# A change to a kernel

A Trainium2 kernel in Tile for eight cores. Each change is traced through the code before it is run; then its result is given, and at the end why.

## The inputs

From the reference program:

~~~python
D_MODEL = 1024
BATCH = 1
SEQ = 2048
DEPTH = 1
CHUNK = 64
Q_BLOCK = 2 * CHUNK
CONV_WIDTH = 31
D_CONV = D_MODEL // 2
SB_HEADS = 8
SB_HEAD_DIM = 64
D_SB = SB_HEADS * SB_HEAD_DIM
EPS = 1e-6
IN_SIZES = (2 * D_CONV, D_CONV, D_SB, D_SB, D_SB, D_SB, D_MODEL, D_MODEL)
D_IN = sum(IN_SIZES)
IN_SPLITS = tuple(int(i) for i in np.cumsum(IN_SIZES)[:-1])
kernel_name = "hybrid_conformer_conv_stickbreaking_gated"
_drawn_inputs = setup_float32
def setup_float32(seed: int = 0) -> dict:
    key = jax.random.key(0)
    ks = jax.random.split(key, 16)
    f32 = jnp.float32
    x = jax.random.normal(ks[0], (BATCH, SEQ, D_MODEL), f32)
    c = jax.random.normal(ks[1], (BATCH, D_MODEL), f32)
    w_ada = jax.random.normal(ks[2], (DEPTH, D_MODEL, 3 * D_MODEL), f32) * (0.1 * D_MODEL ** -0.5)
    b_small = 0.02 * jax.random.normal(ks[3], (DEPTH, 3 * D_MODEL), f32)
    b_ada = b_small + jnp.concatenate(
        [jnp.zeros((DEPTH, 2 * D_MODEL), f32), jnp.ones((DEPTH, D_MODEL), f32)], axis=-1)
    norm_g = 1.0 + 0.02 * jax.random.normal(ks[4], (DEPTH, D_MODEL), f32)
    w_in = jax.random.normal(ks[5], (DEPTH, D_MODEL, D_IN), f32) * D_MODEL ** -0.5
    q_gain = 1.0 + 0.02 * jax.random.normal(ks[6], (DEPTH, SB_HEAD_DIM), f32)
    k_gain = 1.0 + 0.02 * jax.random.normal(ks[7], (DEPTH, SB_HEAD_DIM), f32)
    w_dw = jax.random.normal(ks[8], (DEPTH, CONV_WIDTH, D_CONV), f32) * CONV_WIDTH ** -0.5
    b_dw = 0.02 * jax.random.normal(ks[9], (DEPTH, D_CONV), f32)
    ln_g = 1.0 + 0.02 * jax.random.normal(ks[10], (DEPTH, D_CONV), f32)
    ln_b = 0.02 * jax.random.normal(ks[11], (DEPTH, D_CONV), f32)
    w_conv_out = jax.random.normal(ks[12], (DEPTH, D_CONV, D_MODEL), f32) * D_CONV ** -0.5
    w_sb_out = jax.random.normal(ks[13], (DEPTH, D_SB, D_MODEL), f32) * D_SB ** -0.5
    w_out = jax.random.normal(ks[14], (DEPTH, D_MODEL, D_MODEL), f32) * D_MODEL ** -0.5
    return {"x": x, "c": c, "w_ada": w_ada, "b_ada": b_ada, "norm_g": norm_g, "w_in": w_in,
            "q_gain": q_gain, "k_gain": k_gain, "w_dw": w_dw, "b_dw": b_dw, "ln_g": ln_g,
            "ln_b": ln_b, "w_conv_out": w_conv_out, "w_sb_out": w_sb_out, "w_out": w_out}
def setup_float32(seed=0):
    import zlib
    import numpy as np
    out = dict(_drawn_inputs(seed))
    spreads = {}
    factors = {'norm_g': 6.537, 'q_gain': 8.0, 'k_gain': 8.0, 'b_dw': 7.866, 'ln_g': 8.0, 'ln_b': 8.0}
    for name, (base, spread) in spreads.items():
        noise = np.random.default_rng([zlib.crc32(name.encode()), seed]).standard_normal(out[name].shape)
        drawn = base * np.exp(spread * noise) if base else spread * noise
        out[name] = __import__('jax').numpy.asarray(drawn.astype(out[name].dtype))
    for name, factor in factors.items():
        out[name] = (out[name] * factor).astype(out[name].dtype)
    return out
def setup_inputs():
    return {k: jnp.asarray(v).astype(jnp.bfloat16) for k, v in setup_float32(0).items()}
~~~

## The kernel

This version passes the check below.

~~~python
import numpy as np
import ml_dtypes
from contextlib import ExitStack
import concourse.bass as bass
import concourse.tile as tile
from concourse import mybir
from concourse.replica_groups import get_cc_xor_peer_info
BF = mybir.dt.bfloat16
F32 = mybir.dt.float32
ACTF = mybir.ActivationFunctionType
ALU = mybir.AluOpType
AX = mybir.AxisListType
EPS = 1e-6
NC = 8
GROUPS = [list(range(NC))]
def input_shard_spec():
    cores = ("core_a", "core_b", "hbm")
    return {
        "w_ada": (None, None, cores),
        "b_ada": (None, cores),
    }
def _consts():
    eye = np.eye(128, dtype=np.float32)
    rev = eye[::-1].copy()
    a = np.arange(128)
    mask = np.where(a[None, :] > a[:, None], 0.0, -30000.0).astype(np.float32)
    ones = np.full((128, 128), 1.0 / 512, np.float32)
    return np.concatenate([eye, rev, mask, ones], axis=1).astype(ml_dtypes.bfloat16)
def kernel(tc, ins, outs):
    nc = tc.nc
    with ExitStack() as es:
        es.enter_context(tc.manual_schedule())
        _body(tc, nc, es, ins, outs[0])
def _body(tc, nc, es, ins, out):
    PE, ACT, DVE, POOL, SP = nc.tensor, nc.scalar, nc.vector, nc.gpsimd, nc.sync
    x32 = ins["x"][0].rearrange("(n h) d -> n h d", h=32)
    x128 = ins["x"][0].rearrange("(n h) d -> n h d", h=128)
    w_in = ins["w_in"][0].rearrange("(k p) n -> p k n", p=128)
    consts = nc.inline_tensor(_consts(), name="kconsts")
    eyef = nc.inline_tensor(np.eye(24, dtype=np.float32), name="keyef")
    flags = np.ones((NC, 128, 1), np.float32)
    flags[0] = 0.0
    flagt = nc.inline_tensor(flags, name="kflags")
    pw = es.enter_context(tc.sbuf_pool(name="pw", bufs=1))
    mm = es.enter_context(tc.psum_pool(name="mm", bufs=2))
    pa = es.enter_context(tc.sbuf_pool(name="pa", bufs=1))
    early = tc.sbuf_pool(name="early", bufs=1)
    pe_ = early.__enter__()
    p1 = tc.psum_pool(name="p1", bufs=1)
    pp = p1.__enter__()
    def load(dst, src, n=512):
        for c in range(0, src.shape[-1], n):
            SP.dma_start(out=dst[:, c : c + n], in_=src[:, c : c + n])
    cc = pe_.tile([128, 8], BF, name="cc")
    ACT.dma_start(out=cc[:], in_=ins["c"][0].rearrange("(p k) -> p k", k=8))
    wada = pe_.tile([128, 8, 384], BF, name="wada", tag="ws")
    wa = ins["w_ada"][0].rearrange("(p k) n -> p k n", k=8)
    for h in range(2):
        ACT.dma_start(out=wada[:, 4 * h : 4 * h + 4, :], in_=wa[:, 4 * h : 4 * h + 4, :])
    bada = pe_.tile([1, 384], BF, name="bada")
    POOL.dma_start(out=bada[:], in_=ins["b_ada"][:, :])
    kc = pw.tile([128, 512], BF, name="kc")
    POOL.dma_start(out=kc[:], in_=consts[:, :])
    eye = kc[:, 0:128]
    rev = kc[:, 128:256]
    maskb = kc[:, 256:384]
    on512 = kc[:, 384:512]
    ng = pe_.tile([8, 128], BF, name="ng")
    POOL.dma_start(out=ng[:], in_=ins["norm_g"][0].rearrange("(a b) -> a b", b=128))
    ef = pw.tile([24, 24], F32, name="ef")
    POOL.dma_start(out=ef[:], in_=eyef[:, :])
    wdwr = pe_.tile([31, 512], BF, name="wdwr")
    POOL.dma_start(out=wdwr[:], in_=ins["w_dw"][0])
    rows = pe_.tile([14, 128], BF, name="rows")
    POOL.dma_start(out=rows[12:13, 0:64], in_=ins["q_gain"][:, :])
    POOL.dma_start(out=rows[13:14, 0:64], in_=ins["k_gain"][:, :])
    pid = SP.partition_id()
    xt = pw.tile([128, 2, 1024], BF, name="xt")
    SP.dma_start(out=xt[:, 0, :], in_=x128[bass.ds(pid, 1), :, :].rearrange("a p d -> (a p) d"))
    SP.dma_start(out=xt[:, 1, :], in_=x128[bass.ds(pid + 8, 1), :, :].rearrange("a p d -> (a p) d"))
    wqkv = pw.tile([128, 8, 1536], BF, name="wqkv", tag="slotm")
    for k in range(2):
        load(wqkv[:, k, 0:1024], w_in[:, k, 1536:2560])
    epst = pw.tile([128, 1], F32, name="epst")
    DVE.memset(epst[:], EPS)
    mhalf = pw.tile([128, 1], F32, name="mhalf")
    DVE.memset(mhalf[:], -0.5)
    zero = pw.tile([128, 1], F32, name="zero")
    DVE.memset(zero[:], 0.0)
    idle = pw.tile([128, 128], BF, name="idle")
    DVE.memset(idle[:], 0.0)
    def keep_warm(n):
        ps = mm.tile([128, 512], F32, name="warm_ps", tag="mm")
        for i in range(n):
            PE.matmul(ps[:], lhsT=idle[:], rhs=idle[:].unsqueeze(1).broadcast_to([128, 4, 128]), start=i == 0, stop=i == n - 1)
    keep_warm(8)
    ss = pe_.tile([128, 3], F32, name="ss")
    DVE.memset(ss[:], 1024.0)
    csg = pe_.tile([128, 8], F32, name="csg")
    ACT.activation(csg[:], cc[:], ACTF.Sigmoid)
    warm = pe_.tile([128, 1], F32, name="warm")
    ACT.activation(warm[:], epst[:], ACTF.Sqrt)
    cact = pe_.tile([128, 8], BF, name="cact")
    DVE.tensor_mul(cact[:], csg[:], cc[:])
    mod_ps = mm.tile([1, 384], F32, name="mod_ps", tag="mm")
    for k in range(8):
        PE.matmul(mod_ps[:], lhsT=cact[:, k : k + 1], rhs=wada[:, k, :], start=k == 0, stop=k == 7)
    modr = pe_.tile([1, 384], F32, name="modr")
    DVE.tensor_add(modr[:], mod_ps[:], bada[:])
    keep_warm(11)
    mod24 = pw.tile([24, 128], F32, name="mod24")
    with tc.collective(replica_groups=GROUPS, shared_outs=[mod24[:]], sems=1) as col:
        (sem,) = col.sems
        inc = col.remote_dma_broadcast_einops(
            mod24[:],
            modr[:].rearrange("o (j e) -> o j e", e=128),
            remote_sem=sem,
            repeat="R o j e -> S (R j o) e",
        )
        col.wait_inc(sem, inc, acquire=[mod24[:]])
    DVE.tensor_copy(wqkv[0:1, 2:8, 0:1].rearrange("p k o -> p (k o)"), modr[0:1, 0:6])
    for k in range(2, 8):
        load(wqkv[:, k, 0:1024], w_in[:, k, 1536:2560])
    xh = pe_.tile([64, 1024], BF, name="xh")
    SP.dma_start(
        out=xh[0:32, :], in_=x32[bass.ds((pid * 4 + 63) % 64, 1), :, :].rearrange("a p d -> (a p) d")
    )
    SP.dma_start(out=xh[32:64, :], in_=x32[bass.ds(pid * 4 + 31, 1), :, :].rearrange("a p d -> (a p) d"))
    flag = pw.tile([128, 1], F32, name="flag")
    SP.dma_start(out=flag[:], in_=flagt[bass.ds(pid, 1), :, :].rearrange("a p d -> (a p) d"))
    for k in range(8):
        load(wqkv[:, k, 1024:1536], w_in[:, k, 2560:3072])
    wglu = pw.tile([128, 8, 1024], BF, name="wglu", tag="slotg")
    for k in range(8):
        load(wglu[:, k, :], w_in[:, k, 0:1024])
    wgab = pw.tile([128, 8, 1024], BF, name="wgab", tag="sloth")
    wga = wgab[:, :, 0:512]
    wgb = wgab[:, :, 512:1024]
    for k in range(8):
        load(wga[:, k, :], w_in[:, k, 1024:1536])
    for k in range(8):
        load(wgb[:, k, :], w_in[:, k, 3072:3584])
    rcv = pw.tile([128, 8, 4, 128], BF, name="rcv")
    sq = pe_.tile([128, 1024], BF, name="sq")
    rs0 = pe_.tile([128, 3], F32, name="rs0")
    rs = pe_.tile([128, 3], F32, name="rs")
    dhi = pe_.tile([128, 3, 128], BF, name="dhi")
    dlo = pe_.tile([128, 3, 128], BF, name="dlo")
    def scale_diag(a):
        ACT.activation(rs0[:, a : a + 1], ss[:, a : a + 1], ACTF.Sqrt, scale=1.0 / 1024, bias=epst[:])
        DVE.reciprocal(rs[:, a : a + 1], rs0[:, a : a + 1])
        DVE.tensor_scalar(dhi[:, a, :], eye, rs[:, a : a + 1], None, op0=ALU.mult)
        DVE.scalar_tensor_tensor(dlo[:, a, :], eye, rs[:, a : a + 1], dhi[:, a, :], op0=ALU.mult, op1=ALU.subtract)
    sq2 = pe_.tile([128, 1024], BF, name="sq2")
    ACT.activation(sq[:], xt[:, 0, :], ACTF.Square, accum_out=ss[:, 0:1])
    DVE.scalar_tensor_tensor(
        sq2[:], xt[:, 1, :], 1.0, xt[:, 1, :], op0=ALU.mult, op1=ALU.mult, accum_out=ss[:, 1:2]
    )
    scale_diag(0)
    scale_diag(1)
    POOL.dma_start(out=rows[12:13, 64:128], in_=ins["q_gain"][:, :])
    POOL.dma_start(out=rows[13:14, 64:128], in_=ins["k_gain"][:, :])
    POOL.dma_start(out=rows[0:4, :], in_=ins["b_dw"][0].rearrange("(a b) -> a b", b=128))
    POOL.dma_start(out=rows[4:8, :], in_=ins["ln_g"][0].rearrange("(a b) -> a b", b=128))
    POOL.dma_start(out=rows[8:12, :], in_=ins["ln_b"][0].rearrange("(a b) -> a b", b=128))
    POOL.memset(rcv[64:128], 0.0)
    gps = mm.tile([128, 8], BF, name="gps", tag="mm")
    PE.transpose(gps[:], ng[:], eye[0:8, 0:8])
    ngc = pw.tile([128, 8], F32, name="ngc")
    DVE.tensor_copy(ngc[:], gps[:])
    hT = pw.tile([128, 8, 320], BF, name="hT")
    xps = [pp.tile([128, 2, 256], F32, name="xp", tag="x", bufs=4) for _ in range(4)]
    for q in range(4):
        for i in range(2):
            j = 2 * q + i
            for a in range(2):
                o_ = xps[q][:, i, 128 * a : 128 * a + 128]
                lw = xt[:, a, 128 * j : 128 * j + 128]
                PE.matmul(o_, lhsT=lw, rhs=dhi[:, a, :], start=True, stop=False)
                PE.matmul(o_, lhsT=lw, rhs=dlo[:, a, :], start=False, stop=True)
    mps = mm.tile([128, 24], F32, name="mps", tag="mm")
    PE.transpose(mps[:], mod24[:], ef[:])
    keep_warm(4)
    gs = pw.tile([128, 8], F32, name="gs")
    shf = pw.tile([128, 8], F32, name="shf")
    DVE.scalar_tensor_tensor(gs[:], mps[:, 8:16], 1.0, ngc[:], op0=ALU.add, op1=ALU.mult)
    DVE.tensor_copy(shf[:], mps[:, 0:8])
    def modulate(eng, o_, i_, j):
        if eng is DVE:
            DVE.tensor_scalar(o_, i_, gs[:, j : j + 1], shf[:, j : j + 1], op0=ALU.mult, op1=ALU.add)
        else:
            ACT.activation(o_, i_, ACTF.Identity, bias=shf[:, j : j + 1], scale=gs[:, j : j + 1])
    for j in (0, 2, 1, 3, 4, 6, 5, 7):
        modulate(
            (DVE, ACT)[j // 2 % 2],
            hT[:, j, :].rearrange("p (a c) -> p a c", a=2)[:, :, 32:160],
            xps[j // 2][:, j % 2, :].rearrange("p (a c) -> p a c", a=2),
            j,
        )
    ACT.activation(sq[0:64, :], xh[:], ACTF.Square, accum_out=ss[0:64, 2:3])
    scale_diag(2)
    def hrev(j):
        return hT[:, j, :].rearrange("p (a c) -> p a c", a=2)[:, :, 159:31:-1]
    def hone(j, a):
        return hT[:, j, 160 * a + 32 : 160 * a + 160]
    def hfwd(j):
        return hT[:, j, :].rearrange("p (a c) -> p a c", a=2)[:, :, 32:160]
    mhl = pw.tile([128, 128], BF, name="mhl")
    DVE.memset(mhl[:], 0.0)
    DVE.tensor_copy(mhl[0:24, :], mod24[:])
    cols = pw.tile([128, 14], F32, name="cols")
    gain = pw.tile([128, 1], F32, name="gain")
    wdwT = pw.tile([128, 4, 31], F32, name="wdwT")
    wdwB = pw.tile([128, 4, 31], BF, name="wdwB")
    diags = {}
    def small_columns():
        rps = mm.tile([128, 14], BF, name="rps", tag="mm")
        PE.transpose(rps[:], rows[:], eye[0:14, 0:14])
        dps = mm.tile([128, 4, 32], BF, name="dps", tag="mm")
        for t in range(4):
            PE.transpose(dps[:, t, 0:31], wdwr[:, 128 * t : 128 * t + 128], eye[0:31, 0:31])
        DVE.tensor_copy(cols[:], rps[:])
        DVE.tensor_scalar(gain[:], cols[:, 12:13], cols[:, 13:14], 0.125, op0=ALU.mult, op1=ALU.mult)
        DVE.tensor_copy(wdwT[:], dps[:, :, 0:31])
        DVE.tensor_copy(wdwB[:], dps[:, :, 0:31])
    def build_diag(t, a=0, b=31):
        if a == 0:
            diags[t] = pa.tile([128, 31, 128], BF, name="diag", tag="diag", bufs=3)
        POOL.tensor_mul(
            diags[t][:, a:b, :],
            eye.unsqueeze(1).broadcast_to([128, b - a, 128]),
            wdwB[:, t, a:b].unsqueeze(2).broadcast_to([128, b - a, 128]),
        )
    snd = pe_.tile([64, 8, 4, 128], BF, name="snd", tag="ws")
    sndv = pe_.tile([64, 8, 2, 128], BF, name="sndv")
    rcvv = pw.tile([64, 8, 2, 128], BF, name="rcvv")
    def qk_mm(a, i):
        qk = pp.tile([128, 512], F32, name="qk", tag="x", bufs=4)
        for k in range(8):
            PE.matmul(qk[:], lhsT=hone(k, a), rhs=wqkv[:, k, 512 * i : 512 * i + 512], start=k == 0, stop=k == 7)
        sqk = pe_.tile([128, 512], F32, name="sqk", tag="sqk", bufs=2)
        ACT.activation(sqk[:], qk[:], ACTF.Square)
        s8 = pe_.tile([128, 8], F32, name="s8", tag="s8", bufs=2)
        DVE.tensor_reduce(s8[:], sqk[:].rearrange("p (h d) -> p h d", d=64), axis=AX.X, op=ALU.add)
        r8 = pe_.tile([128, 8], F32, name="r8", tag="r8", bufs=2)
        ACT.activation(r8[:], s8[:], ACTF.Sqrt, scale=1.0 / 64, bias=epst[:])
        i8 = pe_.tile([128, 8], F32, name="i8", tag="i8", bufs=2)
        DVE.reciprocal(i8[:], r8[:])
        qn = pe_.tile([128, 8, 64], BF, name="qn", tag="qn", bufs=3)
        DVE.tensor_mul(
            qn[:], qk[:].rearrange("p (h d) -> p h d", d=64), i8[:].unsqueeze(2).broadcast_to([128, 8, 64])
        )
        return qn
    def qk_tr(a, i, qn):
        tq = pp.tile([128, 4, 128], BF, name="tq", tag="t", bufs=2)
        for hp in range(4):
            PE.transpose(tq[:, hp, :], qn[:, 2 * hp : 2 * hp + 2, :].rearrange("p h d -> p (h d)"), rev)
        sv = snd[:, :, 2 * i + a, :].rearrange("p (m b) t -> p m b t", b=2)
        if i == 0:
            DVE.tensor_scalar(sv[:, :, 0, :], tq[0:64], gain[0:64, :], None, op0=ALU.mult)
            ACT.activation(sv[:, :, 1, :], tq[64:128], ACTF.Copy, scale=gain[64:128, :])
        else:
            DVE.tensor_copy(sv[:, :, 0, :], tq[0:64])
            ACT.copy(sv[:, :, 1, :], tq[64:128])
    vp = {}
    def v_half(hp, i):
        if i == 0:
            vp[hp] = mm.tile([128, 2, 256], F32, name="vps", tag="mm")
        vps = vp[hp]
        m = 2 * hp + i
        for k in range(8):
            PE.matmul(
                vps[:, i, :],
                lhsT=wqkv[:, k, 1024 + 128 * m : 1152 + 128 * m],
                rhs=hrev(k),
                start=k == 0,
                stop=k == 7,
            )
        if i == 1:
            sv = sndv[:, 4 * hp : 4 * hp + 4, :, :].rearrange("p (m a) c t -> p m a (c t)", a=2)
            DVE.tensor_copy(sv[:, :, 0, :], vps[0:64])
            ACT.copy(sv[:, :, 1, :], vps[64:128])
    def v_mm(hp):
        v_half(hp, 0)
        v_half(hp, 1)
    def halo_mm():
        hps = [pp.tile([128, 4, 64], F32, name="hps", tag="x", bufs=4) for _ in range(2)]
        for j in range(8):
            lw = xh[:, 128 * j : 128 * j + 128]
            o_ = hps[j // 4][:, j % 4, :]
            PE.matmul(o_, lhsT=lw, rhs=dhi[0:64, 2, 0:64], start=True, stop=False)
            PE.matmul(o_, lhsT=lw, rhs=dlo[0:64, 2, 0:64], start=False, stop=True)
        return hps
    def halo_mod(hps):
        for i in range(4):
            for h in range(2):
                j = 4 * h + i
                halo_o = hT[:, j, :].rearrange("p (a c) -> p a c", a=2)[:, :, 0:32]
                modulate((DVE, ACT)[h], halo_o, hps[h][:, i, :].rearrange("p (a c) -> p a c", a=2), j)
    q0 = qk_mm(0, 0)
    small_columns()
    q1 = qk_mm(0, 1)
    q2 = qk_mm(1, 0)
    hps = halo_mm()
    q3 = qk_mm(1, 1)
    for t in range(2):
        build_diag(t)
    qk_tr(0, 0, q0)
    halo_mod(hps)
    qk_tr(0, 1, q1)
    v_mm(0)
    qk_tr(1, 0, q2)
    v_half(1, 0)
    qk_tr(1, 1, q3)
    v_half(1, 1)
    f2 = "p r c t -> p r (c t)"
    with tc.collective(replica_groups=GROUPS, shared_outs=[rcv[0:64], rcvv[:]], sems=2) as col:
        for d_, s_, sem in ((rcv[0:64], snd[:], col.sems[0]), (rcvv[:], sndv[:], col.sems[1])):
            inc = col.remote_dma_broadcast_einops(
                d_.rearrange(f2), s_.rearrange(f2), remote_sem=sem, rearrange="R p S f -> S p R f"
            )
            col.wait_inc(sem, inc, acquire=[d_])
    wm = pw.tile([128, 2, 8, 1024], BF, name="wm", tag="slotm")
    for c in range(4):
        for k in range(8):
            load(
                wm[:, c // 2, k, 512 * (c % 2) : 512 * (c % 2) + 512],
                w_in[:, k, 3584 + 512 * c : 4096 + 512 * c],
            )
    wco = pw.tile([128, 4, 1024], BF, name="wco")
    for k in range(4):
        load(wco[:, k, :], ins["w_conv_out"][0, 128 * k : 128 * k + 128, :])
    wsb = pw.tile([128, 4, 1024], BF, name="wsb")
    for k in range(4):
        load(wsb[:, k, :], ins["w_sb_out"][0, 128 * k : 128 * k + 128, :])
    p1.__exit__(None, None, None)
    early.__exit__(None, None, None)
    pl = es.enter_context(tc.sbuf_pool(name="pl", bufs=1))
    mm2 = es.enter_context(tc.psum_pool(name="mm2", bufs=1))
    zp = es.enter_context(tc.psum_pool(name="zp", bufs=2))
    tpp = es.enter_context(tc.psum_pool(name="tpp", bufs=2))
    op_ = es.enter_context(tc.psum_pool(name="op", bufs=1))
    turn = [0]
    def bank(shape, name):
        turn[0] = (turn[0] + 1) % 3
        if turn[0] == 2:
            return mm2.tile(shape, F32, name=name, tag="mm2")
        return mm.tile(shape, F32, name=name, tag="mm")
    u = pw.tile([128, 4, 320], BF, name="u")
    ga = pw.tile([128, 4, 256], BF, name="ga")
    gb = pw.tile([64, 8, 256], BF, name="gb")
    sm = pw.tile([128, 16, 256], BF, name="sm")
    yam = sm[:, 0:8, :]
    vsb = pa.tile([128, 16, 64], BF, name="vsb")
    def glu(t):
        b_ps = bank([128, 320], "b_ps")
        for k in range(8):
            PE.matmul(b_ps[:], lhsT=wglu[:, k, 512 + 128 * t : 640 + 128 * t], rhs=hT[:, k, :], start=k == 0, stop=k == 7)
            yield 320
        sg = pw.tile([128, 320], F32, name="sg", tag="sg", bufs=1)
        ACT.activation(sg[:], b_ps[:], ACTF.Sigmoid)
        a_ps = bank([128, 320], "a_ps")
        for k in range(8):
            PE.matmul(a_ps[:], lhsT=wglu[:, k, 128 * t : 128 * t + 128], rhs=hT[:, k, :], start=k == 0, stop=k == 7)
            yield 320
        DVE.tensor_mul(u[:, t, :], a_ps[:], sg[:])
        DVE.tensor_scalar(u[:, t, 0:32], u[:, t, 0:32], flag[:], None, op0=ALU.mult)
    def proj256(ps, w, c0):
        for k in range(8):
            PE.matmul(ps, lhsT=w[:, k, c0 : c0 + 128], rhs=hfwd(k), start=k == 0, stop=k == 7)
            yield 256
    def gate(w, hp, mid=()):
        g_ps = bank([128, 2, 256], "g_ps")
        for i in range(2):
            yield from proj256(g_ps[:, i, :], w, 256 * hp + 128 * i)
            if i == 0:
                for f, t in mid:
                    f(t)
        sg = pw.tile([128, 2, 256], F32, name="sgg", tag="sgg", bufs=1)
        ACT.activation(sg[:], g_ps[:], ACTF.Sigmoid)
        return g_ps, sg
    def gate_a(hp, mid=()):
        g_ps, sg = yield from gate(wga, hp, mid)
        DVE.tensor_mul(ga[:, 2 * hp : 2 * hp + 2, :], g_ps[:], sg[:])
    def half4(ps, w, c0, a, mid=()):
        for i in range(4):
            for k in range(8):
                PE.matmul(
                    ps[:, i, :],
                    lhsT=w[:, k, c0 + 128 * i : c0 + 128 * i + 128],
                    rhs=hone(k, a),
                    start=k == 0,
                    stop=k == 7,
                )
                yield 128
            if i == 1:
                for f, t in mid:
                    f(t)
    def gate_b(a, mid=(), end=()):
        g_ps = bank([128, 4, 128], "g_ps")
        yield from half4(g_ps, wgb, 0, a, mid)
        for f, t in end:
            f(t)
        sg = pw.tile([128, 4, 128], F32, name="sgb", tag="sgg", bufs=1)
        ACT.activation(sg[:], g_ps[:], ACTF.Sigmoid)
        gv = gb[:, :, 128 * a : 128 * a + 128].rearrange("p (m b) t -> p m b t", b=2)
        for b in range(2):
            DVE.tensor_mul(gv[:, :, b, :], g_ps[64 * b : 64 * b + 64], sg[64 * b : 64 * b + 64])
    def mgate_b(q, a, mid=(), end=()):
        m_ps = bank([128, 4, 128], "m_ps")
        yield from half4(m_ps, wm[:, 1], 512 * q, a, mid)
        ACT.activation(sm[:, 8 + 4 * q : 12 + 4 * q, 128 * a : 128 * a + 128], m_ps[:], ACTF.Sigmoid)
        for f, t in end:
            f(t)
    def mgate(hp, mid=(), end=()):
        m_ps = bank([128, 2, 256], "m_ps")
        for i in range(2):
            yield from proj256(m_ps[:, i, :], wm[:, 0], 256 * hp + 128 * i)
            if i == 0:
                for f, t in mid:
                    f(t)
        ACT.activation(sm[:, 2 * hp : 2 * hp + 2, :], m_ps[:], ACTF.Sigmoid)
        for f, t in end:
            f(t)
    uc = pl.tile([128, 4, 256], F32, name="uc")
    ucb = pl.tile([128, 4, 256], BF, name="ucb")
    def conv(t, n=31):
        c_ps = bank([128, 2, 128], "c_ps")
        uv = u[:, t, :].rearrange("p (a c) -> p a c", a=2)
        for j in range(n):
            PE.matmul(c_ps[:], lhsT=diags[t][:, j, :], rhs=uv[:, :, j + 2 : j + 130], start=j == 0, stop=j == n - 1)
            yield 256
        cv = c_ps[:].rearrange("p a c -> p (a c)")
        ACT.activation(uc[:, t, :], cv, ACTF.Identity, bias=cols[:, t : t + 1])
        if n == 31:
            ACT.activation(ucb[:, t, :], cv, ACTF.Identity, bias=cols[:, t : t + 1])
    def conv_dve(t, j0):
        uv = u[:, t, :].rearrange("p (a c) -> p a c", a=2)
        ucv = uc[:, t, :].rearrange("p (a c) -> p a c", a=2)
        for j in range(j0, 31):
            src = uv[:, :, j + 2 : j + 130]
            if j == 0:
                DVE.tensor_scalar(ucv, src, wdwT[:, t, 0:1], cols[:, t : t + 1], op0=ALU.mult, op1=ALU.add)
            else:
                DVE.scalar_tensor_tensor(ucv, src, wdwT[:, t, j : j + 1], ucv, op0=ALU.mult, op1=ALU.add)
            yield
    def conv_round(t):
        ACT.activation(ucb[:, t, :], uc[:, t, :], ACTF.Copy)
    lnt = {}
    lnp = {}
    def ln_mean():
        mean = bank([128, 256], "mean")
        for t in range(4):
            PE.matmul(mean[:], lhsT=on512, rhs=ucb[:, t, :], start=t == 0, stop=t == 3)
            yield 256
        for t in range(4):
            DVE.tensor_sub(uc[:, t, :], uc[:, t, :], mean[:])
    def ln_sq(t):
        if t == 0:
            lnt["xsq"] = pl.tile([128, 4, 256], BF, name="xsq", tag="lnt", bufs=1)
        ACT.activation(lnt["xsq"][:, t, :], uc[:, t, :], ACTF.Square)
    rc = pl.tile([128, 2], F32, name="rc")
    rhl = pl.tile([128, 2, 2], BF, name="rhl")
    def ln_var():
        var = bank([128, 2], "var")
        for a in range(2):
            for t in range(4):
                PE.matmul(
                    var[:, a : a + 1],
                    lhsT=lnt["xsq"][:, t, 128 * a : 128 * a + 128],
                    rhs=on512[:, 0:1],
                    start=t == 0,
                    stop=t == 3,
                )
                yield 64
        DVE.tensor_scalar(rc[:], var[:], EPS, None, op0=ALU.add)
        POOL.tensor_tensor(rc[:], rc[:], mhalf[:].broadcast_to([128, 2]), op=ALU.pow)
        POOL.tensor_copy(rhl[:, 0, :], rc[:])
        POOL.tensor_sub(rhl[:, 1, :], rc[:], rhl[:, 0, :])
    def ln_rstd():
        r1 = bank([128, 256], "r1")
        lnp[0] = r1
        for a in range(2):
            for h in range(2):
                PE.matmul(
                    r1[:, 128 * a : 128 * a + 128],
                    lhsT=rhl[:, h, a : a + 1].broadcast_to([128, 128]),
                    rhs=eye,
                    start=h == 0,
                    stop=h == 1,
                )
                yield 128
    sls = {}
    def ln_a(t):
        DVE.tensor_mul(uc[:, t, :], uc[:, t, :], lnp[0][:])
    def ln_b(t):
        sl = pl.tile([128, 256], F32, name="sl", tag="sl", bufs=4)
        sls[t] = sl
        ACT.activation(sl[:], uc[:, t, :], ACTF.Sigmoid, scale=cols[:, 4 + t : 5 + t], bias=cols[:, 8 + t : 9 + t])
    def ln_c(t):
        if t == 0:
            lnt["u3"] = pl.tile([128, 4, 256], BF, name="u3", tag="lnt", bufs=1)
        u3 = lnt["u3"]
        sl = sls[t]
        DVE.tensor_scalar(
            uc[:, t, :], uc[:, t, :], cols[:, 4 + t : 5 + t], cols[:, 8 + t : 9 + t], op0=ALU.mult, op1=ALU.add
        )
        DVE.tensor_mul(sl[:], sl[:], ga[:, t, :])
        DVE.tensor_mul(u3[:, t, :], uc[:, t, :], sl[:])
    def ya(q, a):
        ts_ = slice(128 * a, 128 * a + 128)
        y_ps = bank([128, 4, 128], "y_ps")
        for i in range(4):
            c0 = 512 * q + 128 * i
            for k in range(4):
                PE.matmul(y_ps[:, i, :], lhsT=wco[:, k, c0 : c0 + 128], rhs=lnt["u3"][:, k, ts_], start=k == 0, stop=k == 3)
                yield 128
        DVE.tensor_mul(yam[:, 4 * q : 4 * q + 4, ts_], y_ps[:], sm[:, 4 * q : 4 * q + 4, ts_])
    wo_ = {}
    def load_wo():
        wo = pw.tile([128, 8, 1024], BF, name="wo", tag="slotg")
        wo_[0] = wo
        for k in range(8):
            load(wo[:, k, :], ins["w_out"][0, 128 * k : 128 * k + 128, :])
    gbc = pl.tile([128, 1024], F32, name="gbc")
    def gate_bc():
        for q in range(2):
            g_ps = bank([128, 512], "gb_ps")
            for i in range(4):
                j = 16 + 4 * q + i
                PE.matmul(
                    g_ps[:, 128 * i : 128 * i + 128],
                    lhsT=eye[:, j : j + 1].broadcast_to([128, 128]),
                    rhs=mhl[:],
                    start=True,
                    stop=True,
                )
                yield 128
            ACT.copy(gbc[:, 512 * q : 512 * q + 512], g_ps[:])
    scaled = []
    def gate_wout(k0, k1):
        scaled.extend(range(k0, k1))
        if len(scaled) == 8:
            done.add("wo")
        for k in range(k0, k1):
            POOL.tensor_mul(wo_[0][:, k, :], wo_[0][:, k, :], gbc[:])
    def kcol(t):
        return rcv[:, t % 8, 2 + t // 8, :]
    def vtrans():
        v_ps = tpp.tile([128, 16, 64], BF, name="v_ps", tag="tp")
        for t in range(16):
            PE.transpose(v_ps[:, t, :], rcvv[:, t % 8, t // 8, :], eye[0:64, 0:64])
        ACT.copy(vsb[:], v_ps[:])
    ostile = pl.tile([64, 2, 8, 128], BF, name="ostile")
    sw = {}
    def keys(t0, n):
        r = t0 % 8
        v = rcv[:, :, 2 + t0 // 8, :]
        return v[:, r : (r - n if r >= n else None) : -1, :]
    def score_chunk(T, c):
        nb = T + 1
        if c == 0:
            s = pa.tile([128, 2049], F32, name="s", tag="s", bufs=2)
            w = pl.tile([128, 2048], BF, name="w", tag="w", bufs=3)
            sw[T] = (s, w)
            POOL.memset(s[:, 0:1], 1.0)
        s, w = sw[T]
        qv = rcv[:, T % 8, T // 8, :]
        n = min(4, nb - c)
        z = zp.tile([128, 4, 128], F32, name="z", tag="z")
        b = 0
        if c == 0:
            PE.matmul(z[:, 0, :], lhsT=eye, rhs=maskb, start=True, stop=False)
            PE.matmul(z[:, 0, :], lhsT=qv, rhs=kcol(T), start=False, stop=True)
            b = 1
        while b < n:
            t0 = T - (c + b)
            m = min(n - b, t0 % 8 + 1)
            PE.matmul(z[:, b : b + m, :], lhsT=qv, rhs=keys(t0, m), start=True, stop=True)
            b += m
        ACT.activation(
            s[:, 1 + 128 * c : 1 + 128 * (c + n)],
            z[:, 0:n, :].rearrange("p b k -> p (b k)"),
            ACTF.Sigmoid,
            scale=-1.0,
        )
    def stick(T, a, b):
        s, w = sw[T]
        init = 1.0 if a == 0 else s[:, a : a + 1]
        DVE.tensor_tensor_scan(
            s[:, 1 + a : 1 + b],
            s[:, 1 + a : 1 + b],
            zero[:].broadcast_to([128, b - a]),
            init,
            op0=ALU.mult,
            op1=ALU.max,
        )
        POOL.tensor_sub(w[:, a:b], s[:, a:b], s[:, 1 + a : 1 + b])
    def first_half(T):
        nb = T + 1
        for c in range(0, nb, 4):
            score_chunk(T, c)
            if c == 4 and nb > 8:
                stick(T, 0, 1024)
            if c + 4 >= nb:
                stick(T, 1024 if nb > 8 else 0, 128 * nb)
            yield
    def second_half(T):
        nb = T + 1
        s, w = sw[T]
        o_ps = op_.tile([128, 64], F32, name="o_ps", tag="o")
        chunks = list(range(0, nb, 8))
        wts = []
        for c in chunks:
            n = min(8, nb - c)
            tp = tpp.tile([128, 1024], BF, name="wt_ps", tag="tp")
            for i in range(n):
                PE.transpose(tp[:, 128 * i : 128 * i + 128], w[:, 128 * (c + i) : 128 * (c + i) + 128], eye)
            wt = pa.tile([128, 1024], BF, name="wt", tag="wt", bufs=2)
            ACT.copy(wt[:, 0 : 128 * n], tp[:, 0 : 128 * n])
            wts.append(wt)
            yield
        for c, wt in zip(chunks, wts):
            for i in range(min(8, nb - c)):
                b = c + i
                PE.matmul(
                    o_ps[:],
                    lhsT=wt[:, 128 * i : 128 * i + 128],
                    rhs=vsb[:, T - b, :],
                    start=b == 0,
                    stop=b == nb - 1,
                )
            if c != chunks[-1]:
                yield
        ob = pa.tile([128, 64], BF, name="ob", tag="ob", bufs=2)
        ACT.copy(ob[:], o_ps[:])
        yield
        ot = op_.tile([64, 128], BF, name="ot", tag="o")
        PE.transpose(ot[:], ob[:], rev)
        ACT.copy(ostile[:, T // 8, T % 8, :], ot[:])
        yield
    small = {}
    S4 = ((3, 0), (2, 513), (0, 898), (1, 1027))
    def first_small():
        s = pa.tile([128, 2049], F32, name="s", tag="s", bufs=2)
        w = pl.tile([128, 2048], BF, name="w", tag="w", bufs=3)
        small["w"] = w
        for T, o in S4:
            POOL.memset(s[:, o : o + 1], 1.0)
        for group in (((3, 0),), ((2, 513), (0, 898)), ((1, 1027),)):
            z = zp.tile([128, 4, 128], F32, name="z", tag="z")
            c = 0
            for T, o in group:
                qv = rcv[:, T, 0, :]
                PE.matmul(z[:, c, :], lhsT=eye, rhs=maskb, start=True, stop=False)
                PE.matmul(z[:, c, :], lhsT=qv, rhs=kcol(T), start=False, stop=True)
                if T:
                    PE.matmul(z[:, c + 1 : c + 1 + T, :], lhsT=qv, rhs=keys(T - 1, T), start=True, stop=True)
                ACT.activation(
                    s[:, o + 1 : o + 129 + 128 * T],
                    z[:, c : c + T + 1, :].rearrange("p b k -> p (b k)"),
                    ACTF.Sigmoid,
                    scale=-1.0,
                )
                c += T + 1
            yield
        for T, o in S4:
            n = 128 * (T + 1)
            DVE.tensor_tensor_scan(
                s[:, o + 1 : o + 1 + n],
                s[:, o + 1 : o + 1 + n],
                zero[:].broadcast_to([128, n]),
                1.0,
                op0=ALU.mult,
                op1=ALU.max,
            )
        POOL.tensor_sub(w[:, 0:1283], s[:, 0:1283], s[:, 1:1284])
        yield
    def second_small():
        w = small["w"]
        blocks = [(T, o, b) for T, o in S4 for b in range(T + 1)]
        wts = []
        for c in (0, 5):
            tp = tpp.tile([128, 1024], BF, name="wt_ps", tag="tp")
            for i, (T, o, b) in enumerate(blocks[c : c + 5]):
                PE.transpose(tp[:, 128 * i : 128 * i + 128], w[:, o + 128 * b : o + 128 * b + 128], eye)
            wt = pa.tile([128, 1024], BF, name="wt", tag="wt", bufs=2)
            ACT.copy(wt[:, 0:640], tp[:, 0:640])
            wts.append(wt)
            yield
        o_ps = op_.tile([128, 4, 64], F32, name="o_ps", tag="o")
        for i, (T, o, b) in enumerate(blocks):
            PE.matmul(
                o_ps[:, T, :],
                lhsT=wts[i // 5][:, 128 * (i % 5) : 128 * (i % 5) + 128],
                rhs=vsb[:, T - b, :],
                start=b == 0,
                stop=b == T,
            )
        ob = pa.tile([128, 4, 64], BF, name="ob4")
        ACT.copy(ob[:], o_ps[:])
        yield
        ot = op_.tile([64, 4, 128], BF, name="ot", tag="o")
        for T in range(4):
            PE.transpose(ot[:, T, :], ob[:, T, :], rev)
        ACT.copy(ostile[:, 0, 0:4, :], ot[:])
        yield
    late = {}
    def open_late():
        t2 = pw.tile([128, 8192], BF, name="late2", tag="sloth")
        late["fall"] = [t2[:], wm[:, 0].rearrange("p k n -> p (k n)")]
        small_ = [pa.tile([128, 3968], BF, name="late", tag="diag", bufs=3) for _ in range(2)]
        late["fin"] = [small_[0][:, 1024 * i : 1024 * i + 1024] for i in range(2)]
        late["yT"] = [small_[1][:, 1024 * i : 1024 * i + 1024].rearrange("p (r d) -> p r d", r=8) for i in range(2)]
        late["orecv"] = [t[0:64, 2048:3072].rearrange("p (r d) -> p r d", r=8) for t in small_]
        late["og"] = [t[:, 3072:3584].rearrange("p (r d) -> p r d", r=4) for t in small_]
        cm = tc.collective(
            replica_groups=GROUPS,
            shared_outs=[late["fall"][0], late["fall"][1], late["orecv"][0], late["orecv"][1]],
            sems=8,
        )
        late["cm"] = cm
        late["col"] = cm.__enter__()
    def send_o(a):
        col = late["col"]
        sem = col.sems[6 + a]
        inc = col.remote_dma_broadcast_einops(
            late["orecv"][a], ostile[:, a], remote_sem=sem, rearrange="R p S f -> S p R f"
        )
        col.wait_inc(sem, inc, acquire=[late["orecv"][a]])
    def gate_o(a):
        ts_ = slice(128 * a, 128 * a + 128)
        og = late["og"][a]
        orv = late["orecv"][a].rearrange("p (m b) t -> p m b t", b=2)
        gv = gb[:].rearrange("p (m b) t -> p m b t", b=2)
        for b in range(2):
            DVE.tensor_mul(og[64 * b : 64 * b + 64], orv[:, :, b, :], gv[:, :, b, ts_])
    def final_y(a, q):
        ts_ = slice(128 * a, 128 * a + 128)
        og = late["og"][a]
        yT = late["yT"][a]
        y_ps = bank([128, 4, 128], "yb_ps")
        for i in range(4):
            c0 = 512 * q + 128 * i
            for k in range(4):
                PE.matmul(y_ps[:, i, :], lhsT=wsb[:, k, c0 : c0 + 128], rhs=og[:, k, :], start=k == 0, stop=k == 3)
                yield 128
        tmp = pl.tile([128, 4, 128], F32, name="ytmp", tag="ytmp", bufs=1)
        DVE.tensor_mul(tmp[:], y_ps[:], sm[:, 8 + 4 * q : 12 + 4 * q, ts_])
        DVE.tensor_add(yT[:, 4 * q : 4 * q + 4, :], tmp[:], yam[:, 4 * q : 4 * q + 4, ts_])
    def final_out(a, n, group):
        yT = late["yT"][a]
        fin = late["fin"][a]
        wo = wo_[0]
        assert len(scaled) == 8
        m = 1024 // n
        f_ps = [bank([128, m], "f_ps") for _ in group]
        for ks in ((0, 1, 2, 3), (4, 5, 6, 7)):
            for i, q in enumerate(group):
                qs = slice(m * q, m * q + m)
                for k in ks:
                    PE.matmul(f_ps[i][:], lhsT=yT[:, k, :], rhs=wo[:, k, qs], start=k == 0, stop=k == 7)
                    yield m
                if 7 in ks:
                    DVE.tensor_add(fin[:, qs], f_ps[i][:], xt[:, a, qs])
                    gather(a, q, n)
    def piece(a, q, n):
        m = 1024 // n
        return late["fall"][a][:, 8 * m * q : 8 * m * q + 8 * m].rearrange("p (r d) -> p r d", r=8)
    def gather(a, q, n):
        col = late["col"]
        sem = col.sems[q if a == 0 else 4 + q]
        m = 1024 // n
        dst = piece(a, q, n)
        for arm in tc.SwitchCoreId([mybir.EngineType.Pool], n=128):
            rank = arm.logical % NC
            if rank:
                peer = get_cc_xor_peer_info(arm.logical, rank, node_id_4=arm.node_id_4)
                col.remote_dma(
                    dst[:, rank, :],
                    late["fin"][a][:, m * q : m * q + m],
                    remote_sem=sem,
                    pid=peer.peer_pid,
                    routing_id=peer.peer_routing_id,
                    dma_engine_mask=peer.peer_dma_mask,
                )
            else:
                total = 0
                for r in range(1, NC):
                    peer = get_cc_xor_peer_info(arm.logical + r, r, node_id_4=arm.node_id_4)
                    total += bin(peer.peer_dma_mask).count("1")
                if (a, q) == (1, 0):
                    col.wait_entry_barrier(synchronizes=[late["fall"][0], late["fall"][1]])
                col.wait_inc(sem, total, acquire=[dst])
    def output(a, n):
        m = 1024 // n
        with tc.If(pid == 0):
            for q in range(n):
                o_ = out[0, 1024 * a : 1024 * a + 1024, m * q : m * q + m].rearrange("(r p) d -> p r d", p=128)
                SP.dma_start(out=o_[:, 0, :], in_=late["fin"][a][:, m * q : m * q + m])
                SP.dma_start(out=o_[:, 1:8, :], in_=piece(a, q, n)[:, 1:8, :])
    def call(f, *args):
        f(*args)
        yield 0
    def taps():
        yield from conv_dve(3, 0)
    def stream():
        yield from glu(3)
        yield from glu(2)
        yield from mgate(0)
        yield from mgate(1)
        yield from glu(0)
        yield from mgate(2)
        build_diag(2, 0, 8)
        yield from gate_bc()
        build_diag(2, 8, 16)
        yield from glu(1)
        build_diag(2, 16, 24)
        yield from call(load_wo)
        yield from mgate(3)
        build_diag(2, 24, 31)
        yield from conv(0)
        yield from conv(1)
        yield from conv(2)
        yield from gate_a(0)
        done.add("conv")
        yield from gate_a(1)
        done.add("ga")
        yield from gate_b(1)
        yield from mgate_b(0, 1)
        yield from gate_b(0)
        done.add("gb")
        yield from mgate_b(1, 1)
        yield from wait("u3", "late")
        yield from ya(0, 1)
        yield from ya(1, 1)
        yield from wait("og")
        yield from final_y(1, 0)
        yield from final_y(1, 1)
        yield from wait("wo")
        yield from final_out(1, 2, (0,))
        yield from final_out(1, 2, (1,))
        yield from spare
        yield from ya(0, 0)
        yield from ya(1, 0)
    def other_gates():
        for q in range(2):
            yield from mgate_b(q, 0)
    spare = other_gates()
    done = set()
    def wait(*names):
        while not done.issuperset(names):
            n = next(spare, None)
            yield 10**6 if n is None else n
    def need(name):
        while name not in done:
            fill(1)
    def run(g):
        for _ in g:
            pass
    def ln_round():
        need("conv")
        for _ in tap:
            pass
        conv_round(3)
    def each(f):
        for t in range(4):
            f(t)
    def ln_scale():
        run(ln_rstd())
        each(ln_a)
    def ln_out():
        need("ga")
        each(ln_c)
        done.add("u3")
    def late_start():
        need("gb")
        open_late()
        send_o(1)
        done.add("late")
    def late_gate():
        gate_o(1)
        done.add("og")
    hooks = {
        (0, 9): ln_round,
        (1, 11): lambda: run(ln_mean()),
        (0, 8): lambda: each(ln_sq),
        (1, 10): lambda: run(ln_var()),
        (0, 7): ln_scale,
        (1, 9): lambda: each(ln_b),
        (0, 6): ln_out,
        (2, 0): late_start,
        (0, 5): late_gate,
    }
    tap = taps()
    work = stream()
    def fill(n):
        while n > 0:
            c = next(work, None)
            if c is None:
                if n < 10**6:
                    keep_warm(2)
                return
            n -= c
    def more_taps(n):
        for _ in range(n):
            next(tap, None)
    fill(5500)
    steps = []
    for T in range(15, 5, -1):
        steps += [(0, T)] + ([(1, T + 2)] if T <= 13 else [])
    steps += [(2, 0), (1, 7), (0, 5), (1, 6), (0, 4), (3, 0), (1, 5), (1, 4)]
    x = 1000
    for kind, T in steps:
        if (kind, T) in hooks:
            hooks[kind, T]()
        if kind == 0:
            for i, _ in enumerate(first_half(T)):
                fill(x)
                if T < 13:
                    more_taps(3)
            if T == 15:
                vtrans()
        elif kind == 1:
            if 6 <= T <= 13 and T != 8:
                gate_wout(13 - T, 14 - T)
            for _ in second_half(T):
                fill(x)
            more_taps(1)
        else:
            if kind == 2:
                gate_wout(5, 6)
            for _ in (first_small if kind == 2 else second_small)():
                fill(x)
    send_o(0)
    fill(3000)
    gate_o(0)
    fill(10**9)
    last = [final_y(0, 0), final_y(0, 1), final_out(0, 4, (0, 1)), final_out(0, 4, (2, 3))]
    for g in last:
        for _ in g:
            pass
    late["cm"].__exit__(None, None, None)
    output(1, 2)
    output(0, 4)
~~~

## The check

Each version is built for the chip and then run in the instruction-level simulator with its race detector on. The run must end, and the outputs must be finite and agree with the reference within bounds. A version can fail by a data race, a semaphore race, a deadlock, NaN or inf, wrong values, a read of memory that it has not written, or a refusal by the build. The simulator fills memory that was never written with NaN and refuses most reads of bytes that still belong to an earlier tile. Tile gives a tile its slot at its first write; tiles of one tag take their slots in the order in which the code first writes them, while other ready work may be reordered; a deadlock over slots is found when the kernel is built.

## Change 1, to the kernel above

~~~diff
--- before.py
+++ after.py
@@ -817,13 +817,13 @@
         yield from glu(1)
         build_diag(2, 16, 24)
         yield from call(load_wo)
-        yield from mgate(3)
+        yield from conv(0)
         build_diag(2, 24, 31)
-        yield from conv(0)
         yield from conv(1)
         yield from conv(2)
+        done.add("conv")
+        yield from mgate(3)
         yield from gate_a(0)
-        done.add("conv")
         yield from gate_a(1)
         done.add("ga")
         yield from gate_b(1)
@@ -840,18 +840,19 @@
         yield from wait("wo")
         yield from final_out(1, 2, (0,))
         yield from final_out(1, 2, (1,))
-        yield from spare
-        yield from ya(0, 0)
-        yield from ya(1, 0)
-    def other_gates():
-        for q in range(2):
-            yield from mgate_b(q, 0)
-    spare = other_gates()
+        while spare:
+            yield from spare_piece()
+    spare = [(mgate_b, 0), (mgate_b, 1), (ya, 0), (ya, 1)]
+    def spare_piece():
+        if spare and (spare[0][0] is mgate_b or "u3" in done):
+            f, q = spare.pop(0)
+            yield from f(q, 0)
+        else:
+            yield 10**6
     done = set()
     def wait(*names):
         while not done.issuperset(names):
-            n = next(spare, None)
-            yield 10**6 if n is None else n
+            yield from spare_piece()
     def need(name):
         while name not in done:
             fill(1)
@@ -882,13 +883,13 @@
         gate_o(1)
         done.add("og")
     hooks = {
-        (0, 9): ln_round,
-        (1, 11): lambda: run(ln_mean()),
-        (0, 8): lambda: each(ln_sq),
-        (1, 10): lambda: run(ln_var()),
-        (0, 7): ln_scale,
-        (1, 9): lambda: each(ln_b),
-        (0, 6): ln_out,
+        (1, 11): ln_round,
+        (0, 8): lambda: run(ln_mean()),
+        (1, 10): lambda: each(ln_sq),
+        (0, 7): lambda: run(ln_var()),
+        (1, 9): ln_scale,
+        (0, 6): lambda: each(ln_b),
+        (1, 8): ln_out,
         (2, 0): late_start,
         (0, 5): late_gate,
     }
~~~

### Trace

1. The diff by hunk.
 - Hunk 1: in `stream()`, `mgate(3)` moves from before `conv(0)` to after `conv(2)`. `build_diag(2, 24, 31)` now follows `conv(0)`, and `done.add("conv")` moves ahead of `gate_a(0)`. Touched: `sm[:, 6:8]`, `wm[:, 0]`, tag `diag`, the rotating banks.
 - Hunk 2: generator `spare` becomes a list of four pairs consumed by `spare_piece()`. `ya(0, 0)` and `ya(1, 0)` may now run inside `wait`. Touched: `sm`/`yam`, `lnt["u3"]`, banks.
 - Hunk 3: the seven layer-norm hooks each move one step later. Touched: `uc`, `ucb`, tags `lnt` and `sl`, `rc`, `rhl`, `lnp[0]`.

2. Diagonal build. Does `conv(2)` read taps 24 to 30 before they are written? `build_diag(2, 24, 31)` is emitted after `conv(0)` and before `conv(1)`, so it still precedes `conv(2)`, which reads `diags[t][:, j, :]`. The tile was created by `build_diag(2, 0, 8)`, and `if a == 0` does not create it again. Tag `diag` has three slots: t=0, 1, 2. The two `late` tiles take slots 0 and 1 in `open_late`, behind `need("gb")`, which comes after all three convolutions in the stream. Closed.

3. `mgate(3)` moved. It reads `wm[:, 0]`, which `open_late` later hands to peers as `late["fall"][1]`. Could a peer write there while the weights are still needed? `late_start` calls `need("gb")` first, and `done.add("gb")` stands after `gate_b(0)`, itself after `mgate(3)`. The reads are therefore traced before the collective opens with that buffer in `shared_outs`, and `wait_entry_barrier` still precedes the use of `fall`. The first reader of `sm[:, 6:8]` is `ya(1, ...)`: the stream's call is later, and the spare call needs `u3`, which needs `ga`, again after `mgate(3)`. Closed.

4. `load_wo` and `gate_wout`. Everything ahead of `load_wo` is unchanged, so `wo_[0]` exists as early as before. The indices run T=13→0, 12→1, 11→2, 10→3, 9→4, the kind-2 step→5, 7→6, 6→7: eight values, so `done.add("wo")` fires at (1, 6). Closed.

5. Hook order. The steps run (0,15), (0,14), (0,13), (1,15), ..., (0,9), (1,11), (0,8), (1,10), (0,7), (1,9), (0,6), (1,8), (2,0), (1,7), (0,5), (1,6), (0,4), (3,0), (1,5), (1,4). The new hooks therefore fire as round (1,11), mean (0,8), square (1,10), variance (0,7), scale (1,9), sigmoid (0,6), out (1,8), late (2,0), gate (0,5). All keys occur, and the data order is unchanged.
 - `ln_round` waits for `conv`, which covers `ucb[:, 0:3]`; it drains `tap` before `conv_round(3)`, so all 31 taps of `uc[:, 3]` are traced. Later `next(tap, None)` calls do nothing.
 - `u3` takes the single `lnt` slot at (1,8); the last reader of `xsq` is `ln_var` at (0,7).
 - `ln_b` reads `uc` at (0,6), before `ln_c` rewrites it at (1,8). The four `sl` tiles have four slots.

6. PSUM banks. `bank` rotates over two `mm` slots and one `mm2` slot. The distance from variance to scale shrinks: between (0,7) and (1,9) there is only `first_half(7)`, 8 blocks, two `fill(1000)` calls. A gate tile stays open for 16·256 = 4096 units, so an unfinished `g_ps` can span both hooks. Can the build then find a slot cycle? With `g_ps` at position k, `var` takes k+1 and `r1` takes k+2; three consecutive positions always give two `mm` slots and the `mm2` slot, all distinct. The previous holders, k-2 and k-1, have their readers already traced. `ln_a` consumes `r1` at once, and the next allocation at k+3 comes after `g_ps` has its sigmoid and multiply. Mean to variance is 3+5 fills, 8000 units, so a gate open at the mean has closed. `keep_warm` inside `fill` runs only once the stream has ended. Each new pairing fits; no cycle.

7. The convolution is the longest holder, at 31·256 = 7936. The mean now comes at (0,8), after `need("conv")` at (1,11), so no hook that takes a bank can meet an open `c_ps`. Closed.

8. `spare_piece`. The list names `mgate_b` and `ya`, both defined above it, and `f(q, 0)` matches `mgate_b(q, a)` and `ya(q, a)`. Could `ya(0, 0)` run without `u3`? The test `"u3" in done` guards it, and `done.add("u3")` follows `each(ln_c)`, which writes all four slices. In-place `yam` then rewrites `sm[:, 4q:4q+4, 0:128]` from itself, once per q, since `pop(0)` removes the pair.
 - Are columns 0 to 127 of `yam` complete before `final_y(0, q)`? `while spare` ends the stream and `fill(10**9)` drains it before `last`. `sm[:, 8:16, 0:128]` comes from the two `mgate_b` pieces, popped first.

9. Endless Python loops. In `wait`, an empty list or a missing `u3` yields 10**6, which ends any ordinary `fill`. At the final `while spare`, `u3` is already done because `wait("u3", "late")` was passed. `need("conv")`, `need("ga")` and `need("gb")` all concern flags set before the first `wait` in the stream, so each ends. `wait("og")` is released at (0,5) and `wait("wo")` at (1,6). `fill(10**9)` comes after both. No spin remains.

10. Late part. `send_o(1)` reads `ostile[:, 1]`, T = 8 to 15; `second_half(8)` is at (1,8), before (2,0). The semaphore indices and the gather order, a=1 before a=0, are untouched, and every core traces the same sequence.

11. Weighing. No step found a read before its write, a slot cycle or a shared buffer released early. The riskiest new access is the early `ya(q, 0)` read of `u3`, closed by `"u3" in done`; next is `var` and `r1` beside an open gate tile, closed by the three distinct banks. The forecast is a pass.

Verdict before the run: it passes the check (chance of passing: 93 in 100).

### Result

The version passed the check.

## Why change 1 passed

A near version deadlocked:

~~~text
concourse.bass_interp.DeadlockException: Deadlock detected!
Tile f_ps_1889 (needed by I-1890, InstMatmult from kernel.py::762) is waiting for a slot of tag 'mm2' of pool 'mm2' (bufs=1); all of that tag's slots are held by m_ps_1778.
If the tiles on a line above must be live at the same time, raise bufs= for their tag or give some of them another tag.
Core 0, ins I-1891, InstMatmult from kernel.py::762 deadlocked waiting for instruction I-1890, InstMatmult from kernel.py::762 to start in instruction I-1891
Core 0, ins I-1896, InstMatmult from kernel.py::573 deadlocked waiting for instruction I-1891, InstMatmult from kernel.py::762 to start in instruction I-1896
[cut]
~~~

From that version to this one:

~~~diff
--- before.py
+++ after.py
@@ -841,17 +841,17 @@
         yield from final_out(1, 2, (0,))
         yield from final_out(1, 2, (1,))
-        yield from spare
-    def other_gates():
-        for q in range(2):
-            yield from mgate_b(q, 0)
-        while "u3" not in done:
+        while spare:
+            yield from spare_piece()
+    spare = [(mgate_b, 0), (mgate_b, 1), (ya, 0), (ya, 1)]
+    def spare_piece():
+        if spare and (spare[0][0] is mgate_b or "u3" in done):
+            f, q = spare.pop(0)
+            yield from f(q, 0)
+        else:
             yield 10**6
-        for q in range(2):
-            yield from ya(q, 0)
-    spare = other_gates()
     done = set()
     def wait(*names):
         while not done.issuperset(names):
-            yield next(spare, 10**6)
+            yield from spare_piece()
     def need(name):
         while name not in done:
~~~

The fragile place is `wait`, which runs spare work while the stream is blocked. `bank` rotates over three places (two `mm` slots, one `mm2`), so a tile left open in `mm2` survives two further allocations and blocks the third. Under `tc.manual_schedule()` TensorE matmuls keep the order in which the kernel writes them.

In the near version `wait` did `yield next(spare, 10**6)`: one yielded step of `mgate_b`, then the names were tested again. A hook such as `late_gate` can set its flag between two `fill` calls. The loop then ends with `m_ps` half accumulated, its remaining matmuls and its sigmoid left for a later resume of `spare`. The two `final_y` calls take the other two banks, and the next `f_ps` needs the bank of `m_ps`. That matches the message: `f_ps_1889` waits for tag `mm2`, held by `m_ps_1778`. The matmuls that would free it stand behind on the same queue. The message does not say where the suspension fell. By a count of the `fill` units it was `wait("og")`: the stream reaches it during step (1, 7), and `late_gate` sets the flag at (0, 5), inside the first spare `mgate_b`. That `m_ps` is the 29th tile from `bank` and the first `f_ps` is the 32nd, and both fall on `mm2`. I-1896 is not one of the missing matmuls: line 762 is the `f_ps` matmul of `final_out`, and line 573 is the mask matmul of `score_chunk`, which only queues behind it.

Here `yield from f(q, 0)` runs a started piece to its last reader before `while not done.issuperset(names)` is tested, so the stream cannot allocate past an open spare tile. The passing kernel's `n = next(spare, None)` also stopped mid-piece; no printed line closes that, so it rested on where its flags fell.

On a chip. No chip run of this version is shown, and a pass in the simulator leaves that open.

The trace in hindsight. The forecast was right. 

Step 6 came nearest: it has the rule that three consecutive bank positions are distinct and notes that the allocation at k+3 comes after the first tile's readers, but applied this only to `g_ps` with `var` and `r1`. Step 8 checked names, the `u3` guard and the order of `pop(0)`, yet did not ask whether a piece could be left half done when `wait` ends; step 9 asked only whether the loops end. So the deciding protection, `yield from f(q, 0)` run whole before the flags are tested, was not stated, and step 11 named the `u3` read as the riskiest access instead. The pass settles, for the simulator, the doubts over the moved hooks and the bank pairings.

To carry over. When filler work is interleaved into a TensorE stream through a generator, check whether it can be suspended with a PSUM tile open, and count the allocations the stream makes before that tile's last reader is issued.
